# A change to a kernel

A Trainium2 kernel in raw Bass. Each change is traced through the code before it is run; then its result is given, and at the end why.

## The inputs

From the reference program:

~~~python
D_MODEL = 1024
BATCH = 1
SEQ = 256
DEPTH = 1
MEM_LEN = 256
EPS = 1e-5
NEG = -1e30
RET_HEADS = 4
RET_DK = 64
RET_DV = 128
RET_CHUNK = 128
MOBA_HEADS = 8
MOBA_HD = 64
MOBA_BLOCK = 256
MOBA_TOPK = 3
MOBA_QCHUNK = 32
MEM_HEADS = 4
MEM_HD = 128
N_BRANCH = 3
N_EXPERTS = 32
TOP_K = 4
D_FF = D_MODEL
SWIGLU_LIMIT = 7.0
SWIGLU_ALPHA = 1.702
MOE_BLOCK = 256
RET_Q = RET_HEADS * RET_DK
RET_V = RET_HEADS * RET_DV
MOBA_W = MOBA_HEADS * MOBA_HD
MEM_W = MEM_HEADS * MEM_HD
IN_SPLITS = (RET_Q, RET_Q, RET_V, RET_V, MOBA_W, MOBA_W, MOBA_W, MEM_W, N_BRANCH * D_MODEL)
D_IN = sum(IN_SPLITS)
SPLIT_POINTS = tuple(int(v) for v in np.cumsum(IN_SPLITS)[:-1])
kernel_name = "hybrid_retention_moba_memory_moe"
_drawn_inputs = setup_inputs
def setup_inputs(seed: int = 0) -> dict:
    key = jax.random.key(seed)
    ks = jax.random.split(key, 24)
    f32 = jnp.float32
    def nrm(k, shape, fan_in):
        return jax.random.normal(k, shape, f32) * (fan_in ** -0.5)
    def gain(k, shape):
        return 1.0 + 0.02 * jax.random.normal(k, shape, f32)
    L = DEPTH
    return {
        "x": jax.random.normal(ks[0], (BATCH, SEQ, D_MODEL), f32),
        "mem": jax.random.normal(ks[1], (BATCH, MEM_LEN, D_MODEL), f32),
        "g_mix": gain(ks[2], (L, D_MODEL)),
        "w_in": nrm(ks[3], (L, D_MODEL, D_IN), D_MODEL),
        "b_gate": 0.01 * jax.random.normal(ks[4], (L, N_BRANCH * D_MODEL), f32),
        "g_ret_out": gain(ks[5], (L, RET_DV)),
        "g_moba_q": gain(ks[6], (L, MOBA_HD)),
        "g_moba_k": gain(ks[7], (L, MOBA_HD)),
        "g_mem": gain(ks[8], (L, D_MODEL)),
        "w_mem_kv": nrm(ks[9], (L, D_MODEL, 2 * MEM_W), D_MODEL),
        "g_mem_q": gain(ks[10], (L, MEM_HD)),
        "g_mem_k": gain(ks[11], (L, MEM_HD)),
        "w_br_ret": nrm(ks[12], (L, RET_V, D_MODEL), RET_V),
        "w_br_moba": nrm(ks[13], (L, MOBA_W, D_MODEL), MOBA_W),
        "w_br_mem": nrm(ks[14], (L, MEM_W, D_MODEL), MEM_W),
        "w_out": nrm(ks[15], (L, D_MODEL, D_MODEL), D_MODEL),
        "g_ffn": gain(ks[16], (L, D_MODEL)),
        "w_router": nrm(ks[17], (L, D_MODEL, N_EXPERTS), D_MODEL),
        "b_router": 0.01 * jax.random.normal(ks[18], (L, N_EXPERTS), f32),
        "w_mlp1": nrm(ks[19], (L, N_EXPERTS, D_MODEL, 2 * D_FF), D_MODEL),
        "b_mlp1": 0.01 * jax.random.normal(ks[20], (L, N_EXPERTS, 2 * D_FF), f32),
        "w_mlp2": nrm(ks[21], (L, N_EXPERTS, D_FF, D_MODEL), D_FF),
        "b_mlp2": 0.01 * jax.random.normal(ks[22], (L, N_EXPERTS, D_MODEL), f32),
    }
def setup_inputs(seed=0):
    import zlib
    import numpy as np
    out = dict(_drawn_inputs(seed))
    spreads = {}
    factors = {'b_gate': 3.87,
     'g_moba_q': 11.473,
     'g_moba_k': 2.851,
     'g_mem': 4.56,
     'g_mem_q': 2.995,
     'g_mem_k': 2.812,
     'b_mlp1': 21.599,
     'b_mlp2': 24.789,
     'g_ret_out': 5.028,
     'b_router': 3.814,
     'g_ffn': 2.829}
    for name, (base, spread) in spreads.items():
        noise = np.random.default_rng([zlib.crc32(name.encode()), seed]).standard_normal(out[name].shape)
        drawn = base * np.exp(spread * noise) if base else spread * noise
        out[name] = __import__('jax').numpy.asarray(drawn.astype(out[name].dtype))
    for name, factor in factors.items():
        out[name] = (out[name] * factor).astype(out[name].dtype)
    return out
~~~

## The kernel

This version passes the check below. Parts that the changes do not touch are left out, as marked.

~~~python
import concourse.bass as bass
from concourse import mybir
from contextlib import ExitStack
F32 = mybir.dt.float32
F32R = mybir.dt.float32r
I32 = mybir.dt.int32
U32 = mybir.dt.uint32
ALU = mybir.AluOpType
ACT = mybir.ActivationFunctionType
AX = mybir.AxisListType
P = 128
S = 256
TT = S // P
D = 1024
KC = D // P
# ... lines 16 to 19 left out
NE = 32
# ... lines 21 to 23 left out
SL = 64
# ... lines 25 to 29 left out
BRANCH_ORDER = [(n, br) for n in range(2) for br in ("moba", "ret", "mem")]
# ... lines 31 to 35 left out
UNITS = [(g, hk) for g, (_, kc) in enumerate(GROUPS) for hk in range(kc // 4)]
N_MIX = len(UNITS)
# ... lines 38 to 40 left out
SPLIT_UNITS = [m for m, (g, _) in enumerate(UNITS) if GROUPS[g][0] not in NATIVE_GROUPS]
# ... lines 42 to 46 left out
W1U, W2U = 8, 4
IU = W1U + W2U
Q_GROUPS = ["rqk", "mq", "mk", "cq", "ck"]
# ... lines 50 to 54 left out
        units = [m for m in SPLIT_UNITS if UNITS[m][0] == g]
# ... lines 56 to 100 left out
LATE = [("cnt",), ("off",), ("tabT",), ("tab",)] + [("b2", t, n) for t in range(TT) for n in range(2)]
END = IU
LATE_PE = {(0, 2): [("tab",)], (0, END): LATE[4:6], (1, 0): [LATE[6]], (1, 1): [LATE[7]]}
LATE_DVE = {(0, 0): [("tab",)], (0, END): LATE[4:6], (1, 0): LATE[6:8]}
# ... lines 105 to 143 left out
def build(nc, a, out):
    ctx = ExitStack()
    with ctx:
        def sem(name):
            return ctx.enter_context(nc.semaphore(name))
        def sb(name, shape, dt=F32, scope=ctx):
            return scope.enter_context(nc.sbuf_tensor(name, shape, dt))
        first = ExitStack()
# ... lines 152 to 154 left out
        first = ExitStack()
# ... lines 156 to 158 left out
        X = sb("X", [P, TT, D])
        first = ExitStack()
# ... lines 161 to 163 left out
        first = ExitStack()
        mTl = sb("mTl", [P, KC, S], F32R, scope=first)
        first.close()
        hx = sb("hx", [P, TT, D])
        first = ExitStack()
        mTh = sb("mTh", [P, KC, S], F32R, scope=first)
        first.close()
        mT = sb("mT", [P, KC, S])
        misc = sb("misc", [P, MISC])
        ident, before, ones, slotn = (misc[:, i * P:(i + 1) * P] for i in range(4))
# ... lines 174 to 197 left out
        MG = sb("MG", [P, TT, NE])
        rt = sb("rt", [NE, 96])
        selw = sb("selw", [NE, 2, MAX_ITEMS])
        tabT = sb("tabT", [NE, 2, S])
        PG = sb("PG", [P, 2, TT, MAX_ITEMS])
        posi, gi = PG[:, 0, :, :], PG[:, 1, :, :]
# ... lines 204 to 213 left out
        V = {g: sb(f"V_{g}", [P, TT, 512], scope=mix) for g in ("rv", "cv", "mv", "rg")}
# ... lines 215 to 217 left out
        PT = [PTs[:, i * 512:(i + 1) * 512] for i in range(4)]
# ... lines 219 to 225 left out
        sq = gates[:, 0, 0:D]
        rgs = mem[:, 1, :].rearrange("p (t n) -> p t n", t=TT)
        tmp = V["rv"]
        hTf = PTs[:, :].rearrange("p (k s) -> p k s", s=S)
        y = hx
# ... lines 231 to 233 left out
        first = ExitStack()
        mix_hi.append(sb(f"mix_hi{MIX_HL}", [P, 2048], F32R, scope=first))
        first.close()
        hi_raw.append(sb(f"hi_raw{MIX_HL}", [P, 2048]))
# ... lines 238 to 255 stand in the diff
        banks = [PS[:, i * 512:(i + 1) * 512] for i in range(8)]
        pair = [PS[:, i * 1024:(i + 1) * 1024].rearrange("p (t n) -> p t n", t=TT) for i in range(2)]
        def bank(key):
            return banks[4 + TASKS[key] % 4]
        raw_in = [sem(f"raw_in{i}") for i in range(MIX_RING)]
        ring_in = [sem(f"ring_in{i}") for i in range(IU)]
        x_half = [sem(f"x_half{t}") for t in range(TT)]
        mem_in, const_in, table_in, bcast_in, b1_in, b2_in = (sem(n) for n in ("mem_in", "const_in", "table_in", "bcast_in", "b1_in", "b2_in"))
        unit_used = sem("unit_used")
# ... lines 265 to 275 left out
        y_done = sem("y_done")
        x2_done = sem("x2_done")
        silu_done = sem("silu_done")
        xt_done = sem("xt_done")
        row0_done, logits_done = sem("row0_done"), sem("logits_done")
# ... lines 281 to 287 stand in the diff
        bias_in = [sem(f"bias_in{i}") for i in range(2)]
        rout = sem("rout")
        rexp = sem("rexp")
# ... lines 291 to 300 stand in the diff
        yc = sem("yc")
        sc_pe, sc_add = sem("sc_pe"), sem("sc_add")
        out_dma = sem("out_dma")
# ... lines 304 to 307 left out
        def mix_high_part(m):
            return mix_hi[HI_SLOT[SPLIT_UNITS.index(m)]]
        def in_sbuf(eng, key):
            n = TASKS[key]
            eng.wait_ge(bank_read[n % 4], n // 4 + 1)
        def late_in_sbuf(eng, key):
# ... lines 314 to 324 stand in the diff
        block = ctx.enter_context(nc.Block())
        @block.sync
        def _(sp):
            for t in range(TT):
                sp.dma_start(X[:, t, :], a["x"][0, t * P:(t + 1) * P, :]).then_inc(x_half[t], 16)
# ... lines 330 to 340 left out
            for m, (g, hk) in enumerate(UNITS):
                if m >= MIX_RING:
                    sp.wait_ge(unit_used, m - MIX_RING + 1)
                sp.dma_start(raw[m % MIX_RING][:, :].rearrange("p (k n) -> p k n", k=4),
                             mixer_source(g, hk)).then_inc(raw_in[m % MIX_RING], 16)
                if m == 1:
                    sp.dma_start(mem[:, :, :], a["mem"].rearrange("o (t p) d -> p (o t) d", p=P)).then_inc(mem_in, 16)
            def mixer_left(u):
                if u == 0:
                    sp.wait_ge(silu_done, 2)
                elif u <= 3:
                    sp.wait_ge(unit_used, UNITS_DONE[GI["out0"] - 1])
                elif u == 4:
                    sp.wait_ge(y_done, 4)
                elif u <= 8:
# ... lines 356 to 391 stand in the diff
        def _(pool):
            def load_router(pool):
                pool.dma_start(gffn[:, :], a["g_ffn"][0:1, :].to_broadcast([P, D])).then_inc(bcast_in, 16)
                pool.dma_start(brt[:, :], a["b_router"][0:1, :].to_broadcast([P, NE])).then_inc(bcast_in, 16)
                pool.dma_start(wr[:, :, :], a["w_router"][0].rearrange("(k p) e -> p k e", p=P)).then_inc(bcast_in, 16)
            pool.wait_ge(unit_used, 4)
# ... lines 398 to 408 left out
            pool.memset(b1s[64:P, :].bitcast(F32), 0.0).then_inc(zeroed, 1)
            pool.wait_ge(silu_done, 2)
            pool.wait_ge(y_done, 4)
# ... lines 412 to 422 stand in the diff
            act.dma_start(gains[:, :], a["gains"]).then_inc(const_in, 16)
            def roots(name, count, n):
                i = NORMS.index(name)
# ... lines 426 to 428 left out
                act.activation(stat[:, 1, 16 * i:16 * i + count], stat[:, 0, 16 * i:16 * i + count], ACT.Sqrt,
                               bias=eps, scale=1.0 / n).then_inc(sd_done, 1)
            def row_squares(name, src):
                i = NORMS.index(name)
# ... lines 433 to 440 left out
            def mix_high(m):
                k = SPLIT_UNITS.index(m)
                act.wait_ge(raw_in[m % MIX_RING], 16 * (m // MIX_RING + 1))
                if HI_LAST[k] is not None:
                    act.wait_ge(unit_used, SPLIT_UNITS[HI_LAST[k]] + 1)
# ... lines 446 to 448 left out
                act.activation(mix_high_part(m)[:, :], raw[m % MIX_RING][:, :], ACT.Copy).then_inc(wh_done, 1)
# ... lines 450 to 462 left out
            for step in STEPS:
# ... lines 464 to 493 left out
                else:
# ... lines 495 to 513 left out
                    elif kind == "pT":
# ... lines 515 to 519 left out
                        act.activation(PT[h % 4][:, 0:n], b[:, 0:n], ACT.Copy).then_inc(read_sem(key), 1)
# ... lines 521 to 525 left out
                    elif kind == "yT":
                        n, t = key[1:]
                        act.wait_ge(task_done, TASKS[key] + 1)
                        act.activation(hTh[:, 4 * n:4 * n + 4, t * P:(t + 1) * P], b.rearrange("p (c s) -> p c s", s=P),
                                       ACT.Copy).then_inc(part_high, 1)
                    elif kind == "xT":
                        t, kk = key[1:]
                        act.wait_ge(task_done, TASKS[key] + 1)
                        if t == 0:
                            for c in range(4):
                                ins = act.activation(mT[:, 4 * kk + c, t * P:(t + 1) * P], b[:, c * P:(c + 1) * P], ACT.Copy,
                                                     scale=fcol[:, 4 * kk + c:4 * kk + c + 1])
                            ins.then_inc(read_sem(key), 1)
                        if (t, kk) == (1, 1):
# ... lines 540 to 548 stand in the diff
                            act.activation(e4[:, t, :], v8[:, t, 0:4], ACT.Exp, bias=nv[:, t:t + 1],
                                           accum_out=se[:, t:t + 1]).then_inc(rexp, 1)
# ... lines 551 to 555 left out
                if step == ("group", "br_mem1"):
                    load_table(ACT.Sqrt, 1)
                    act.wait_ge(b1_in, 32)
                    act.activation(b1s[0:64, :], b1raw, ACT.Copy).then_inc(b1h, 1)
                for n, t in {("half", "out0"): [(0, 0), (0, 1)], ("group", "out1"): [(1, 0)], ("half", "out1"): [(1, 1)]}.get(step, []):
                    act.wait_ge(x2_done, TT * n + t + 1)
# ... lines 562 to 605 stand in the diff
                ins.then_inc(s, 1)
                dve.wait_ge(s, value)
            def reciprocal_roots(name, count):
                i = NORMS.index(name)
                dve.wait_ge(sd_done, i + 1)
                linked(dve.reciprocal(stat[:, 2, 16 * i:16 * i + count], stat[:, 1, 16 * i:16 * i + count]), rs_done, i + 1)
                return stat[:, 2, 16 * i:16 * i + count]
            def row_norm(i, src, dst):
                r = reciprocal_roots(NORMS[i], TT)
                for t in range(TT):
# ... lines 616 to 622 stand in the diff
                k = SPLIT_UNITS.index(m)
                dve.wait_ge(wh_done, k + 1)
                dve.tensor_tensor(rest[m % MIX_RING][:, :], raw[m % MIX_RING][:, :], mix_high_part(m)[:, :].bitcast(F32), ALU.subtract)\
                    .then_inc(wl_done, 1)
            dve.memset(spare[:, :], 1.0).then_inc(warm, 1)
            row_norm(0, X, hx)
            dve.wait_ge(const_in, 16 * N_CONST)
            for step in STEPS:
# ... lines 631 to 633 left out
                if step[0] in ("group", "half"):
# ... lines 635 to 644 left out
                    if g == "rqk":
                        dve.wait_ge(unit_used, UNITS_DONE[GI[g]])
                        dve.tensor_copy(tq[0][:, :, :], P2).then_inc(free, 1)
                    elif g in ("mq", "mk", "cq", "ck"):
# ... lines 649 to 651 left out
                        dve.tensor_reduce(stat[:, 0, 16 * i:16 * i + TT * heads], sq.rearrange("p (g d) -> p g d", d=hd),
                                          AX.X, ALU.add).then_inc(ss_done, 1)
# ... lines 654 to 673 left out
                    elif g.startswith("br_"):
# ... lines 675 to 682 left out
                        else:
                            linked(dve.tensor_tensor(tmp[:, :, :], P2, gates[:, :, col:col + 512], ALU.mult), free, GI[g] // 2 + 1)
                            k = 2 * n + (br == BRANCH_ORDER[-1][1]) + 1
                            if k % 2:
                                first = f"br_{BRANCH_ORDER[0][1]}{n}"
                                dve.wait_ge(pair_sem(first), GI[first] // 2 + 1)
                            linked(dve.tensor_tensor(y[:, :, half], y[:, :, half], tmp[:, :, :], ALU.add), y_done, k)
                    elif g.startswith("out"):
                        n = int(g[-1])
                        half = slice(512 * n, 512 * n + 512)
                        rows = {("half", "out0"): [0, 1], ("group", "out1"): [0], ("half", "out1"): [1]}.get(step, [])
# ... lines 694 to 806 left out
                elif kind == "pos":
# ... lines 808 to 818 left out
                    dve.tensor_scalar(nv[:, :], v8[:, :, 0], -1.0, None, ALU.mult).then_inc(rout, 1)
                    dve.wait_ge(rout, RI["mi1"])
                    linked(dve.tensor_copy(i8f[:, :, :], i8[:, :, :]), rout, RI["if"])
                    for t in range(TT):
                        dve.tensor_tensor(oh[:, t, :, :], iota32.rearrange("p (o e) -> p o e", o=1).to_broadcast([P, 4, NE]),
                                          i8f[:, t, 0:4].rearrange("p (k o) -> p k o", o=1).to_broadcast([P, 4, NE]),
                                          ALU.is_equal).then_inc(rout, 1)
                    dve.wait_ge(rout, RI["oh1"])
                    for t in range(TT):
                        dve.tensor_reduce(MG[:, t, :], oh[:, t, :, :].rearrange("p k e -> p e k"), AX.X, ALU.add).then_inc(rout, 1)
                    dve.wait_ge(task_done, TASKS[key] + 1)
                    dve.scalar_tensor_tensor(posm, b[:, 0:TT * NE].rearrange("p (t e) -> p t e", t=TT), 1.0,
                                             MG[:, :, :], ALU.add, ALU.mult).then_inc(done, 1)
                    in_sbuf(dve, key)
                    dve.tensor_scalar(posm, posm, -1.0, None, ALU.add).then_inc(rout, 1)
# ... lines 834 to 839 left out
                    linked(dve.tensor_tensor(e4[:, :, :], e4[:, :, :],
                                             se[:, TT:2 * TT].rearrange("p (t o) -> p t o", o=1).to_broadcast([P, TT, 4]), ALU.mult),
                           rout, RI["w4"])
                    for t in range(TT):
                        dve.tensor_tensor(ohw[:, t, :, :], oh[:, t, :, :],
                                          e4[:, t, :].rearrange("p (k o) -> p k o", o=1).to_broadcast([P, 4, NE]),
                                          ALU.mult).then_inc(rout, 1)
                    dve.wait_ge(rout, RI["ow1"])
                    for t in range(TT):
# ... lines 849 to 859 stand in the diff
                if kind == "cnt":
                    dve.wait_ge(late_done, LATE.index(key) + 1)
                    dve.tensor_copy(rt[:, 0:1], b[0:NE, 0:1]).then_inc(done, 1)
                    late_in_sbuf(dve, key)
                    dve.wait_ge(rout, RI["g1"])
                    linked(dve.tensor_scalar(rt[:, 1:4], thresholds[0:NE, :], rt[:, 0:1], None, ALU.is_lt), rout, RI["g3"])
                    linked(dve.tensor_reduce(rt[:, 4:5], rt[:, 1:4], AX.X, ALU.add), rout, RI["n"])
                elif kind == "tabT":
                    dve.wait_ge(late_done, LATE.index(key) + 1)
                    dve.tensor_copy(tabT[:, :, :], b[0:NE, :].rearrange("p (a s) -> p a s", a=2)).then_inc(done, 1)
                elif kind == "off":
                    dve.wait_ge(late_done, LATE.index(key) + 1)
                    linked(dve.tensor_copy(rt[:, 5:6], b[0:NE, 0:1]), rout, RI["off"])
                    dve.tensor_copy(items[0:1, MAX_ITEMS:MAX_ITEMS + 1], b[0:1, 2:3]).then_inc(done, 1)
                    linked(dve.tensor_scalar(rt[:, 6:9], iota32[0:NE, 0:3], rt[:, 5:6], None, ALU.add), rout, RI["offr"])
                    sel = [rt[:, 16 + 16 * r:32 + 16 * r] for r in range(3)]
                    for r in range(3):
                        dve.tensor_scalar(sel[r], iota32[0:NE, 0:16], rt[:, 6 + r:7 + r], rt[:, 1 + r:2 + r], ALU.is_equal, ALU.mult)\
                            .then_inc(rout, 1)
                    dve.wait_ge(rout, RI["s3"])
                    linked(dve.tensor_tensor(selw[:, 0, NE:], sel[0], sel[1], ALU.add), rout, RI["t1"])
                    linked(dve.tensor_tensor(selw[:, 0, NE:], selw[:, 0, NE:], sel[2], ALU.add), rout, RI["t2"])
                    linked(dve.scalar_tensor_tensor(selw[:, 1, NE:], sel[1], 2.0, sel[0], ALU.mult, ALU.add), rout, RI["u1"])
                    linked(dve.scalar_tensor_tensor(selw[:, 1, NE:], sel[2], 3.0, selw[:, 1, NE:], ALU.mult, ALU.add), rout, RI["u2"])
                    dve.tensor_scalar(selw[:, 1, NE:], selw[:, 1, NE:], -float(SL), None, ALU.mult).then_inc(rout, 1)
                    dve.tensor_copy(selw[:, 0, 0:NE], ident[0:NE, 0:NE]).then_inc(rout, 1)
                    dve.memset(selw[:, 1, 0:NE], 0.0).then_inc(rout, 1)
                elif kind == "tab":
                    dve.wait_ge(late_done, LATE.index(key) + 1)
                    m = MAX_ITEMS - NE
                    dve.tensor_copy(posi[:, :, NE:], b[:, 0:2 * m].rearrange("p (t j) -> p t j", t=TT)).then_inc(rout, 1)
                    dve.tensor_copy(gi[:, :, NE:], b[:, 2 * m:4 * m].rearrange("p (t j) -> p t j", t=TT)).then_inc(rout, 1)
                    dve.tensor_copy(bsel[:, NE:], b[0:64, 4 * m:5 * m]).then_inc(rout, 1)
                    dve.tensor_copy(items[0:1, 0:NE], iota32[0:1, :]).then_inc(rout, 1)
                    dve.tensor_copy(items[0:1, NE:MAX_ITEMS], b[0:1, 5 * m:6 * m]).then_inc(done, 1)
                elif kind == "b2":
                    t, n = key[1:]
# ... lines 897 to 914 stand in the diff
                dve.wait_ge(swi, 4 * j + 2)
# ... lines 916 to 926 stand in the diff
            dve.wait_ge(rout, RI["bsel"])
            body(1)
# ... lines 929 to 943 stand in the diff
                for _ in range(count):
                    pe.transpose(pair[GI["out1"] % 2][:, 0, 0:P], ident, ident)
            unit = 0
            for step in STEPS:
                if step[0] == "split":
                    continue
                if step[0] in ("group", "half"):
# ... lines 951 to 970 left out
                    units = list(range(kc // 4))
# ... lines 972 to 976 left out
                    for t, hk in order:
# ... lines 978 to 983 left out
                        for kk in range(4):
                            k = 4 * hk + kk
                            rows = slice(t * P, (t + 1) * P)
                            if g in NATIVE_GROUPS:
                                mm = pe.matmul(pair[gi_ % 2][:, t, :], src[:, k, rows], w[:, kk, :], start=(k == 0), stop=(k == kc - 1))
                            else:
# ... lines 990 to 993 left out
                                mm = pe.matmul(pair[gi_ % 2][:, t, :], parts[1][:, k, rows], wh, start=False, stop=(k == kc - 1))
# ... lines 995 to 1005 left out
                def transposes(src, rows=P, blocks=4):
                    for c in range(blocks):
                        mm = pe.transpose(b[0:P, c * P:(c + 1) * P], src(c), ident)
                    return mm
                if kind == "hT":
# ... lines 1011 to 1013 left out
                    mm = transposes(lambda c: (hx, mem)[s][:, t, (4 * kk + c) * P:(4 * kk + c + 1) * P])
                elif kind == "qT":
                    g, t = key[1:]
                    pe.wait_ge(pair_sem(g), GI[g] // 2 + 1)
                    mm = transposes(lambda c: tq[Q_GROUPS.index(g) % 2][:, t, c * P:(c + 1) * P])
# ... lines 1019 to 1048 left out
                elif kind == "pT":
# ... lines 1050 to 1052 left out
                    mm = transposes(lambda c: probs[h % 4][:, order[c][0] * S + order[c][1] * P:order[c][0] * S + (order[c][1] + 1) * P],
                                    blocks=len(order))
                elif kind == "pv":
# ... lines 1056 to 1061 left out
                    for c, (it, jt) in enumerate(order):
                        last = c + 1 == len(order) or order[c + 1][0] != it
                        mm = pe.matmul(b[:, it * hd:(it + 1) * hd], PT[h % 4][:, c * P:(c + 1) * P], V[vg][:, jt, hh * hd:(hh + 1) * hd],
                                       start=(jt == 0), stop=last)
                elif kind == "oT":
# ... lines 1067 to 1073 left out
                    mm = transposes(lambda c: o[br][:, t, c * P:(c + 1) * P])
                elif kind == "yT":
                    nn, t = key[1:]
                    pe.wait_ge(y_done, 2 * nn + 2)
                    mm = transposes(lambda c: y[:, t, nn * 512 + c * P:nn * 512 + (c + 1) * P])
                elif kind == "xT":
                    t, kk = key[1:]
                    pe.wait_ge(x2_done, TT * kk + t + 1)
                    mm = transposes(lambda c: X[:, t, (4 * kk + c) * P:(4 * kk + c + 1) * P])
                elif kind == "pos":
# ... lines 1084 to 1086 left out
                    mm = pe.matmul(b[:, NE:2 * NE], before, MG[:, 1, :], start=False, stop=True)
                mm.then_inc(task_done, 1)
                if key == ("xT", TT - 1, 1):
                    for kk in range(2):
                        for t in range(TT):
# ... lines 1092 to 1098 left out
                            if kk == 1:
                                lm.then_inc(logits_done, 1)
                    keep_warm(28)
            def late_task(key):
                kind, b, n = key[0], late_bank(key), LATE.index(key)
                if n >= 2:
                    pe.wait_ge(late_read[n % 2], n // 2)
                if kind == "cnt":
                    for t in range(TT):
                        mm = pe.matmul(b[0:NE, 0:1], MG[:, t, :], ones[:, 0:1], start=(t == 0), stop=(t == 1))
                elif kind == "tabT":
                    pe.wait_ge(rout, RI["g1"])
                    for t in range(TT):
                        pe.transpose(b[0:NE, t * P:(t + 1) * P], posm[:, t, :], ident)
                        mm = pe.transpose(b[0:NE, S + t * P:S + (t + 1) * P], G[:, t, :], ident)
                elif kind == "off":
                    pe.wait_ge(rout, RI["n"])
                    pe.matmul(b[0:NE, 0:1], before[0:NE, 0:NE], rt[:, 4:5], start=True, stop=True)
                    mm = pe.matmul(b[0:1, 2:3], ones[0:NE, 0:1], rt[:, 4:5], start=True, stop=True)
                elif kind == "tab":
                    pe.wait_ge(rout, RI["sz"])
                    late_in_sbuf(pe, ("tabT",))
                    m = MAX_ITEMS - NE
                    for t in range(TT):
                        rows = slice(t * P, (t + 1) * P)
                        pe.matmul(b[:, t * m:(t + 1) * m], tabT[:, 0, rows], selw[:, 0, NE:], start=True, stop=False)
                        pe.matmul(b[:, t * m:(t + 1) * m], ones[0:NE, :], selw[:, 1, NE:], start=False, stop=True)
                        pe.matmul(b[:, (2 + t) * m:(3 + t) * m], tabT[:, 1, rows], selw[:, 0, NE:], start=True, stop=True)
                    pe.matmul(b[0:64, 4 * m:5 * m], twice, selw[:, 0, NE:], start=True, stop=True)
                    mm = pe.matmul(b[0:1, 5 * m:6 * m], iotap[0:NE, :], selw[:, 0, NE:], start=True, stop=True)
                elif kind == "b2":
                    t, nn = key[1:]
                    pe.wait_ge(b2_in, 32)
                    mm = pe.matmul(b, tabT[:, 1, t * P:(t + 1) * P], b2s[:, nn * 512:nn * 512 + 512], start=True, stop=True)
# ... lines 1133 to 1252 stand in the diff
           w_br_mem, w_out, g_ffn, w_router, b_router, w_mlp1, b_mlp1, w_mlp2, b_mlp2):
    import numpy as np
    import concourse.bacc as bacc
# ... lines 1256 to 1259 left out
    cols = [arrays[n][0].reshape(KC, P).T for n in ("g_mix", "g_mem", "g_ffn")]
# ... lines 1261 to 1271 left out
~~~

## The check

Each version is built for the chip and then run in the instruction-level simulator with its race detector on. The run must end, and the outputs must be finite and agree with the reference within bounds. A version can fail by a data race, a semaphore race, a deadlock, NaN or inf, wrong values, a read of memory that it has not written, or a refusal by the build. The simulator fills memory that was never written with NaN and refuses most reads of bytes that still belong to an earlier tile.

## Change 1, to the kernel above

~~~diff
--- before.py
+++ after.py
@@ -238,18 +238,18 @@
         ring = [merge_raw[3]] + merge_raw[0:3] + [merge_raw[4]] + raw + hi_raw
         XG = sb("XG", [P, KC, SL])
         AT = sb("AT", [P, KC, SL])
-        Y, Y2 = sb("Y", [P, 512]), sb("Y2", [P, 512])
-        sb("unused", [P, 2048])
-        xth = sb("xth", [P, TT, D], F32R)
+        Y = sb("Y", [P, 512])
+        R = sb("R", [P, 512])
+        gate_raw = [sb(f"gate_raw{i}", [P, 2048]) for i in range(2)]
         b1s = sb("b1s", [P, FF2], F32R)
-        xtl = sb("xtl", [P, TT, D], F32R)
-        SG = sb("SG", [P, TT, 2 * SL], F32R)
+        prob_raw = sb("prob_raw", [P, 2048])
+        SG = sb("SG", [P, TT, SL])
         SS = sb("SS", [P, TT, 2 * SL])
         ST = sb("ST", [P, S])
-        SS2 = sb("SS2", [P, TT, 2 * SL])
-        STL = sb("STL", [P, 2 * S])
         BL = sb("BL", [P, 4, SL], F32R)
-        slotw = sb("slotw", [P, 1])
+        sb("b2_and_alibi", [P, 2048 + 1536 - 128 - 3 * 256])
+        low_raw = sb("low_raw", [P, 2048])
+        early = gate_raw + [prob_raw, low_raw, mT[:, :, :].rearrange("p k s -> p (k s)")]
         hview = hT[:, :, :].rearrange("p k s -> p (k s)")
         glu, lin, sig, act_t = (hview[:, i * 512:(i + 1) * 512] for i in range(4))
         PS = ctx.enter_context(nc.psum_tensor("PS", [P, 4096], F32))
@@ -281,7 +281,6 @@
         late_done = sem("late_done")
         late_read = [sem(f"late_read{i}") for i in range(2)]
         warm = sem("warm")
-        xh_done, xl_done = sem("xh_done"), sem("xl_done")
         wh_done, wl_done = sem("wh_done"), sem("wl_done")
         hTh_done, hTl_done = sem("hTh_done"), sem("hTl_done")
         part_high = sem("part_high")
@@ -291,10 +290,11 @@
         b1h, b1l = sem("b1h"), sem("b1l")
         zeroed = sem("zeroed")
         up_used, down_used = sem("up_used"), sem("down_used")
+        early_in = [sem(f"early_in{i}") for i in range(len(early))]
         sg_done = sem("sg_done")
         ss_mat = sem("ss_mat")
-        st_pe, st_act, slw = sem("st_pe"), sem("st_act"), sem("slw")
-        ga_pe, xg = sem("ga_pe"), sem("xg")
+        st_pe, st_act = sem("st_pe"), sem("st_act")
+        ga_pe, rows_act, xt_pe, xg = sem("ga_pe"), sem("rows_act"), sem("xt_pe"), sem("xg")
         swi = sem("swi")
         sgm = sem("sgm")
         tr_pe, at = sem("tr_pe"), sem("at")
@@ -314,11 +314,17 @@
             n = LATE.index(key)
             eng.wait_ge(late_read[n % 2], n // 2 + 1)
         def late_bank(key):
-            return banks[4 + LATE.index(key) % 2]
+            return banks[6 + LATE.index(key) % 2]
         def read_sem(key):
             return bank_read[TASKS[key] % 4]
         def pair_sem(g):
             return pair_free[GI[g] % 2]
+        def weight_tile(j, u):
+            if isinstance(j, int) and j == 1 and u < len(early):
+                return early[u], early_in[u], 16
+            return ring[u], ring_in[u], 16 * (j + 1 if isinstance(j, int) and j < 2 or u >= len(early) else j)
+        def scatter_bank(t, n):
+            return banks[(7, 3, 2, 6)[2 * t + n]]
         def number_of_items(eng):
             late_in_sbuf(eng, ("off",))
             return eng.value_load(items[0:1, MAX_ITEMS:MAX_ITEMS + 1], min_val=0, max_val=MAX_ITEMS - NE - 1) + NE
@@ -356,36 +362,57 @@
                     sp.wait_ge(unit_used, N_MIX - MIX_RING + (u - 5) + 1)
                 else:
                     sp.wait_ge(unit_used, max(m for m in SPLIT_UNITS if HI_SLOT[SPLIT_UNITS.index(m)] == u - 9) + 1)
+            def early_left(u):
+                if u <= 1:
+                    sp.wait_ge(y_done, 4)
+                elif u == 2:
+                    sp.wait_ge(b1l, 1)
+                elif u == 3:
+                    sp.wait_ge(unit_used, N_MIX)
+                else:
+                    sp.wait_ge(logits_done, TT)
             w1, w2 = a["w_mlp1"][0], a["w_mlp2"][0]
-            def load_w1(j, e):
-                for u in range(W1U):
+            def load_w1(j, e, units=range(W1U)):
+                for u in units:
                     if isinstance(j, int) and j == 0:
                         mixer_left(u)
+                    elif isinstance(j, int) and j == 1 and u < len(early):
+                        early_left(u)
+                    elif isinstance(j, int) and j == 2 and u < len(early):
+                        sp.wait_ge(up_used, u + 1)
                     else:
                         sp.wait_ge(up_used, W1U * (j - 1) + u + 1)
-                    sp.dma_start(ring[u][:, :], w1[e, u * P:(u + 1) * P, :].rearrange("e p n -> p (e n)")).then_inc(ring_in[u], 16)
+                    tile, landed, _ = weight_tile(j, u)
+                    sp.dma_start(tile[:, :], w1[e, u * P:(u + 1) * P, :].rearrange("e p n -> p (e n)")).then_inc(landed, 16)
             def load_w2(j, e):
                 for v in range(W2U):
                     if isinstance(j, int) and j == 0:
                         mixer_left(W1U + v)
                     else:
                         sp.wait_ge(down_used, W2U * (j - 1) + v + 1)
-                    sp.dma_start(ring[W1U + v][:, :].rearrange("p (k n) -> p k n", k=2),
-                                 w2[e, 2 * v * P:(2 * v + 2) * P, :].rearrange("e (k p) n -> p (e k) n", p=P))\
-                        .then_inc(ring_in[W1U + v], 16)
-            load_w1(0, slice(0, 1))
-            load_w2(0, slice(0, 1))
-            load_w1(1, slice(1, 2))
+                    tile, landed, _ = weight_tile(j, W1U + v)
+                    sp.dma_start(tile[:, :].rearrange("p (k n) -> p k n", k=2),
+                                 w2[e, 2 * v * P:(2 * v + 2) * P, :].rearrange("e (k p) n -> p (e k) n", p=P)).then_inc(landed, 16)
+            first, second, third = slice(0, 1), slice(1, 2), slice(2, 3)
+            load_w1(0, first, range(5))
+            load_w1(1, second, range(3))
+            load_w1(0, first, range(5, W1U))
+            load_w2(0, first)
+            load_w1(1, second, range(3, len(early)))
+            load_w1(2, third, range(len(early)))
+            load_w1(1, second, range(len(early), W1U))
+            load_w1(2, third, range(len(early), W1U))
+            load_w2(1, second)
             def expert(j):
                 return bass.ds(sp.value_load(items[0:1, bass.ds(j, 1)], min_val=0, max_val=NE - 1), 1)
             late_in_sbuf(sp, ("tab",))
             n_items = number_of_items(sp)
-            with sp.Fori(2, n_items) as j:
+            with sp.Fori(3, n_items) as j:
                 load_w1(j, expert(j))
                 load_w2(j - 1, expert(j - 1))
             load_w2(n_items - 1, expert(n_items - 1))
             for i, (n, t) in enumerate([(n, t) for t in range(TT) for n in range(2)]):
-                sp.wait_ge(sc_add, 4 * (n_items - 2) + (i + 1))
+                sp.wait_ge(sc_add, 4 * (n_items - 1) + (i + 1))
                 sp.dma_start(out[0, t * P:(t + 1) * P, 512 * n:512 * n + 512], X[:, t, 512 * n:512 * n + 512]).then_inc(out_dma, 16)
             sp.wait_ge(out_dma, 16 * 4)
         @block.gpsimd
@@ -412,11 +439,6 @@
             pool.wait_ge(b1l, 1)
             pool.wait_ge(zeroed, 1)
             pool.memset(BL[:, :].bitcast(F32), 0.0).then_inc(zeroed, 1)
-            for t in range(TT):
-                pool.wait_ge(xh_done, t + 1)
-                if t:
-                    pool.wait_ge(xl_done, t)
-                pool.tensor_tensor(xtl[:, t, :], hx[:, t, :], xth[:, t, :].bitcast(F32), ALU.subtract).then_inc(xl_done, 1)
         @block.scalar
         def _(act):
             act.dma_start(misc[:, :], a["misc"]).then_inc(const_in, 16)
@@ -540,9 +562,6 @@
                             act.wait_ge(ss_done, sum(SUMS))
                             roots("x2", TT, D)
                             load_table(ACT.Exp, 2)
-                            for i in range(TT):
-                                act.wait_ge(xt_done, i + 1)
-                                act.activation(xth[:, i, :], hx[:, i, :], ACT.Copy).then_inc(xh_done, 1)
                     elif kind == "pos":
                         act.wait_ge(rout, RI["nv"])
                         for t in range(TT):
@@ -562,44 +581,36 @@
                     act.wait_ge(sq_done, sum(SQUARES[:-1]) + TT * n + t)
                     act.activation(y[:, t, 512 * n:512 * n + 512], X[:, t, 512 * n:512 * n + 512], ACT.Square,
                                    accum_out=stat[:, 1, 8 + TT * n + t:9 + TT * n + t]).then_inc(sq_done, 1)
-            def gathered(i):
+            def gathered_rows(i):
                 act.wait_ge(ga_pe, i + 1)
-                act.activation(XG[:, :, :], banks[6].rearrange("p (k s) -> p k s", s=SL), ACT.Copy).then_inc(xg, 1)
+                act.activation(R[:, :], banks[3], ACT.Copy).then_inc(rows_act, 1)
             def output_rows(i):
                 act.wait_ge(down_used, W2U * (i + 1))
                 act.activation(Y[:, :], banks[2], ACT.Copy).then_inc(yc, 1)
             def scatter_matrix(i):
-                act.activation(ST[:, :], banks[7][:, 0:S], ACT.Copy).then_inc(st_act, 1)
+                act.wait_ge(st_pe, i + 1)
+                act.activation(ST[:, :], banks[6][:, 0:S], ACT.Copy).then_inc(st_act, 1)
             def activations(j):
                 act.wait_ge(tr_pe, j + 1)
                 act.activation(AT[:, :, :].rearrange("p (h c) s -> p h c s", h=2),
-                               banks[3].rearrange("p (c h s) -> p h c s", h=2, s=SL), ACT.Copy).then_inc(at, 1)
+                               banks[5].rearrange("p (c h s) -> p h c s", h=2, s=SL), ACT.Copy).then_inc(at, 1)
             def body(j):
-                later = not isinstance(j, int)
-                if later:
-                    output_rows(j - 2)
-                act.wait_ge(st_pe, j + 1)
-                if later:
-                    scatter_matrix(j - 2)
-                if later or j >= 1:
-                    act.wait_ge(swi, 4 * j)
-                act.activation(slotw[:, :], banks[7][:, S:S + 1], ACT.Copy).then_inc(slw, 1)
+                later = not isinstance(j, int) or j >= 1
                 act.wait_ge(swi, 4 * j + 1)
                 act.activation(sig, glu, ACT.Sigmoid, scale=ALPHA).then_inc(sgm, 1)
-                gathered(j + 1)
+                gathered_rows(j + 1)
+                if later:
+                    output_rows(j - 1)
+                    scatter_matrix(j - 1)
                 activations(j)
-            gathered(0)
+            gathered_rows(0)
             body(0)
             body(1)
             n_items = number_of_items(act)
             with act.Fori(2, n_items) as j:
                 body(j)
-            j = n_items
-            output_rows(j - 2)
-            act.wait_ge(st_pe, j + 1)
-            act.activation(STL[:, :], banks[7], ACT.Copy).then_inc(st_act, 1)
-            act.wait_ge(down_used, W2U * j)
-            act.activation(Y2[:, :], banks[0], ACT.Copy).then_inc(yc, 1)
+            scatter_matrix(n_items - 1)
+            output_rows(n_items - 1)
         @block.vector
         def _(dve):
             def linked(ins, s, value):
@@ -616,7 +627,7 @@
                     dve.tensor_scalar(dst[:, t, :], src[:, t, :], r[:, t:t + 1], None, ALU.mult).then_inc(hx_done, 1)
             def gather_matrix(i):
                 for t in range(TT):
-                    dve.tensor_scalar(SG[:, t, :], slotn, posi[:, t, bass.ds(i, 1)], None, ALU.is_equal).then_inc(sg_done, 1)
+                    dve.tensor_scalar(SG[:, t, :], slotn[:, 0:SL], posi[:, t, bass.ds(i, 1)], None, ALU.is_equal).then_inc(sg_done, 1)
                 dve.tensor_scalar(BL[0:64, 0:4:3, :], ones[0:64, 0:2 * SL].rearrange("p (a s) -> p a s", a=2), bsel[:, bass.ds(i, 1)],
                                   None, ALU.mult).then_inc(sg_done, 1)
             def mix_low(m):
@@ -849,11 +860,16 @@
                         dve.tensor_reduce(G[:, t, :], ohw[:, t, :, :].rearrange("p k e -> p e k"), AX.X, ALU.add).then_inc(rout, 1)
             def scatter_matrix(i):
                 for t in range(TT):
-                    dve.tensor_scalar(SS[:, t, :], slotn, posi[:, t, bass.ds(i, 1)], None, ALU.is_equal).then_inc(ss_mat, 1)
+                    dve.tensor_scalar(SS[:, t, :], slotn, posi[:, t, bass.ds(i, 1)], gi[:, t, bass.ds(i, 1)],
+                                      ALU.is_equal, ALU.mult).then_inc(ss_mat, 1)
+            def gathered(i):
+                dve.wait_ge(xt_pe, i + 1)
+                dve.tensor_copy(XG[:, :, :].rearrange("p (h c) s -> p h c s", h=2),
+                                banks[4].rearrange("p (c h s) -> p h c s", h=2, s=SL)).then_inc(xg, 1)
             def add(i, q):
                 t, n = q // 2, q % 2
                 dve.wait_ge(sc_pe, 4 * i + (q + 1))
-                dve.tensor_tensor(X[:, t, 512 * n:512 * n + 512], X[:, t, 512 * n:512 * n + 512], banks[4 + n], ALU.add)\
+                dve.tensor_tensor(X[:, t, 512 * n:512 * n + 512], X[:, t, 512 * n:512 * n + 512], scatter_bank(t, n), ALU.add)\
                     .then_inc(sc_add, 1)
             def late_task(key):
                 kind, b, done = key[0], late_bank(key), late_read[LATE.index(key) % 2]
@@ -897,18 +913,17 @@
                     dve.wait_ge(late_done, LATE.index(key) + 1)
                     dve.tensor_tensor(X[:, t, 512 * n:512 * n + 512], X[:, t, 512 * n:512 * n + 512], b, ALU.add).then_inc(done, 1)
             def body(j):
-                later = not isinstance(j, int)
-                if later:
-                    dve.wait_ge(st_pe, j)
-                    scatter_matrix(j - 2)
+                looped = not isinstance(j, int)
+                if looped:
+                    for q in range(4):
+                        add(j - 2, q)
                 else:
                     for key in LATE_DVE.get((j, 0), []):
                         late_task(key)
-                dve.wait_ge(st_pe, j + 1)
+                dve.wait_ge(up_used, W1U * j + 1)
+                if looped or j >= 1:
+                    scatter_matrix(j - 1)
                 gather_matrix(j + 1)
-                if later:
-                    for q in range(4):
-                        add(j - 2, q)
                 dve.wait_ge(up_used, W1U * (j + 1))
                 dve.tensor_scalar(glu, PS[:, 0:1024:2], LIMIT, None, ALU.min).then_inc(swi, 1)
                 dve.tensor_scalar(lin, PS[:, 1:1024:2], LIMIT, -LIMIT, ALU.min, ALU.max).then_inc(swi, 1)
@@ -916,11 +931,12 @@
                 dve.scalar_tensor_tensor(lin, lin, 1.0, glu, ALU.add, ALU.mult).then_inc(swi, 1)
                 dve.wait_ge(swi, 4 * j + 3)
                 dve.wait_ge(sgm, j + 1)
-                dve.wait_ge(slw, j + 1)
-                dve.scalar_tensor_tensor(act_t, lin, slotw[:, 0:1], sig, ALU.mult, ALU.mult).then_inc(swi, 1)
-                for key in [] if later else LATE_DVE.get((j, END), []):
+                dve.tensor_tensor(act_t, lin, sig, ALU.mult).then_inc(swi, 1)
+                for key in [] if looped else LATE_DVE.get((j, END), []):
                     late_task(key)
+                gathered(j + 1)
             late_task(("cnt",))
+            gathered(0)
             late_task(("off",))
             late_task(("tabT",))
             body(0)
@@ -929,15 +945,11 @@
             n_items = number_of_items(dve)
             with dve.Fori(2, n_items) as j:
                 body(j)
-            j = n_items
-            dve.wait_ge(st_pe, j)
-            scatter_matrix(j - 2)
-            for t in range(TT):
-                dve.tensor_scalar(SS2[:, t, :], slotn, posi[:, t, bass.ds(j - 1, 1)], None, ALU.is_equal).then_inc(ss_mat, 1)
-            for i, (n, t) in enumerate([(n, t) for t in range(TT) for n in range(2)]):
-                dve.wait_ge(sc_pe, 4 * (j - 2) + (i + 1))
-                dve.tensor_tensor(X[:, t, 512 * n:512 * n + 512], X[:, t, 512 * n:512 * n + 512], banks[3 + i], ALU.add)\
-                    .then_inc(sc_add, 1)
+            dve.wait_ge(st_pe, n_items - 1)
+            scatter_matrix(n_items - 1)
+            for i in (n_items - 2, n_items - 1):
+                for q in range(4):
+                    add(i, q)
         @block.tensor
         def _(pe):
             def keep_warm(count):
@@ -1133,120 +1145,105 @@
                 mm.then_inc(late_done, 1)
             def gather(i):
                 pe.wait_ge(sg_done, 3 * (i + 1))
-                if isinstance(i, int) and i == 0:
-                    pe.wait_ge(xl_done, TT)
-                for k in range(KC):
-                    for part, xt in enumerate((xth, xtl)):
-                        for t in range(TT):
-                            mm = pe.matmul(banks[6][:, k * SL:(k + 1) * SL], xt[:, t, k * P:(k + 1) * P], SG[:, t, 0:SL],
-                                           start=(part == 0 and t == 0), stop=(part == 1 and t == 1))
+                for t in range(TT):
+                    for n in range(2):
+                        mm = pe.matmul(banks[3][n * SL:(n + 1) * SL, :], SG[:, t, :], hx[:, t, n * 512:(n + 1) * 512],
+                                       start=(t == 0), stop=(t == 1))
                 mm.then_inc(ga_pe, 1)
-            def biases(j):
+            def token_transposes(i):
+                pe.wait_ge(rows_act, i + 1)
+                for c in range(4):
+                    mm = pe.transpose(banks[4][:, c * P:(c + 1) * P], R[:, c * P:(c + 1) * P], ident)
+                mm.then_inc(xt_pe, 1)
+            def biases(i):
                 for n in range(2):
                     pe.matmul(banks[n], BL[:, 0:2, :].rearrange("p a s -> p (a s)"), b1s[:, n * 512:(n + 1) * 512],
                               start=True, stop=False)
                     pe.matmul(banks[n], BL[:, 2:4, :].rearrange("p a s -> p (a s)"), b1s[:, D + n * 512:D + (n + 1) * 512],
                               start=False, stop=False)
             def up(j, u):
-                pe.wait_ge(ring_in[u], 16 * (j + 1))
+                tile, landed, count = weight_tile(j, u)
+                pe.wait_ge(landed, count)
                 for n in range(2):
                     for h in range(2):
                         mm = pe.matmul(PS[h * SL:(h + 1) * SL, n * 512:(n + 1) * 512], XG[:, u, :],
-                                       ring[u][:, h * D + n * 512:h * D + (n + 1) * 512], start=False, stop=(u == W1U - 1))
+                                       tile[:, h * D + n * 512:h * D + (n + 1) * 512], start=False, stop=(u == W1U - 1))
                 mm.then_inc(up_used, 1)
-            def down(j, v, out):
-                pe.wait_ge(ring_in[W1U + v], 16 * (j + 1))
+            def down(j, v):
+                tile, landed, count = weight_tile(j, W1U + v)
+                pe.wait_ge(landed, count)
                 for c in range(2):
                     for n in range(2):
-                        mm = pe.matmul(out[n * SL:(n + 1) * SL, :], AT[:, 2 * v + c, :],
-                                       ring[W1U + v][:, c * D + n * 512:c * D + (n + 1) * 512],
+                        mm = pe.matmul(banks[2][n * SL:(n + 1) * SL, :], AT[:, 2 * v + c, :],
+                                       tile[:, c * D + n * 512:c * D + (n + 1) * 512],
                                        start=(v == 0 and c == 0), stop=(v == W2U - 1 and c == 1))
                 mm.then_inc(down_used, 1)
-            def scatter(i, t):
-                if t:
-                    pe.wait_ge(sc_add, 4 * i + 2)
-                for n in range(2):
-                    rows = slice(n * SL, (n + 1) * SL)
-                    pe.matmul(banks[4 + n], ST[rows, t * P:(t + 1) * P], Y[rows, :], start=True, stop=True).then_inc(sc_pe, 1)
+            def scatter_transposes(i):
+                pe.wait_ge(ss_mat, 2 * (i + 1))
+                for t in range(TT):
+                    mm = pe.transpose(banks[6][:, t * P:(t + 1) * P], SS[:, t, :], ident)
+                mm.then_inc(st_pe, 1)
+            def scatter(i):
+                pe.wait_ge(yc, i + 1)
+                pe.wait_ge(st_act, i + 1)
+                for t in range(TT):
+                    for n in range(2):
+                        rows = slice(n * SL, (n + 1) * SL)
+                        pe.matmul(scatter_bank(t, n), ST[rows, t * P:(t + 1) * P], Y[rows, :], start=True, stop=True).then_inc(sc_pe, 1)
             def body(j):
-                later = not isinstance(j, int)
+                looped = not isinstance(j, int)
+                later = looped or j >= 1
                 pe.wait_ge(xg, j + 1)
-                if later or j >= 1:
-                    pe.wait_ge(swi, 4 * j - 2)
-                biases(j)
                 for u in range(W1U):
                     up(j, u)
-                    for key in [] if later else LATE_PE.get((j, u), []):
+                    for key in [] if looped else LATE_PE.get((j, u), []):
                         late_task(key)
-                    if u == 2:
-                        if later:
-                            pe.wait_ge(ss_mat, 2 * (j - 1))
-                            for t in range(TT):
-                                pe.transpose(banks[7][:, t * P:(t + 1) * P], SS[:, t, :], ident)
-                        for t in range(TT):
-                            mm = pe.matmul(banks[7][:, S:S + 1], SG[:, t, :].bitcast(F32), gi[:, t, bass.ds(j, 1)],
-                                           start=(t == 0), stop=(t == 1))
-                        mm.then_inc(st_pe, 1)
-                    if later and u == 4:
-                        pe.wait_ge(yc, j - 1)
-                        pe.wait_ge(st_act, j - 1)
-                        scatter(j - 2, 0)
-                    if later and u == 6:
-                        scatter(j - 2, 1)
-                pe.wait_ge(slw, j + 1)
-                if later:
+                if looped:
                     pe.wait_ge(sc_add, 4 * (j - 1))
                 gather(j + 1)
-                if not later:
+                if not looped:
                     for key in LATE_PE.get((j, END), []):
                         late_task(key)
                     if j == 1:
                         for key in LATE[-2:]:
                             late_in_sbuf(pe, key)
-                if later or j >= 1:
+                if later:
                     pe.wait_ge(at, j)
                     for v in range(W2U):
-                        down(j - 1, v, banks[2])
+                        down(j - 1, v)
+                    scatter_transposes(j - 1)
+                token_transposes(j + 1)
                 pe.wait_ge(swi, 4 * (j + 1))
                 for c in range(4):
-                    mm = pe.transpose(banks[3][:, c * P:(c + 1) * P], act_t[:, c * P:(c + 1) * P], ident)
+                    mm = pe.transpose(banks[5][:, c * P:(c + 1) * P], act_t[:, c * P:(c + 1) * P], ident)
                 mm.then_inc(tr_pe, 1)
-            pe.wait_ge(xh_done, TT)
+                biases(j + 1)
+                if later:
+                    scatter(j - 1)
+            pe.wait_ge(xt_done, TT)
             for n in range(N_TASKS - 4, N_TASKS):
                 pe.wait_ge(bank_read[n % 4], n // 4 + 1)
             late_task(("cnt",))
             keep_warm(6)
             gather(0)
-            late_task(("off",))
-            late_task(("tabT",))
+            token_transposes(0)
             pe.wait_ge(b1h, 1)
             pe.wait_ge(b1l, 1)
             pe.wait_ge(zeroed, 2)
+            biases(0)
+            late_task(("off",))
+            late_task(("tabT",))
             body(0)
             body(1)
             n_items = number_of_items(pe)
             with pe.Fori(2, n_items) as j:
                 body(j)
-            j = n_items
-            pe.wait_ge(xg, j + 1)
-            pe.wait_ge(ss_mat, 2 * j)
-            for i, matrix in enumerate((SS, SS2)):
-                for t in range(TT):
-                    mm = pe.transpose(banks[7][:, i * S + t * P:i * S + (t + 1) * P], matrix[:, t, :], ident)
-            mm.then_inc(st_pe, 1)
-            pe.wait_ge(at, j)
+            pe.wait_ge(sc_add, 4 * (n_items - 1))
+            scatter_transposes(n_items - 1)
+            pe.wait_ge(at, n_items)
             for v in range(W2U):
-                down(j - 1, v, banks[0])
-            pe.wait_ge(yc, j - 1)
-            pe.wait_ge(st_act, j - 1)
-            quarters = [(n, t) for t in range(TT) for n in range(2)]
-            for i, (n, t) in enumerate(quarters):
-                rows = slice(n * SL, (n + 1) * SL)
-                pe.matmul(banks[3 + i], STL[rows, t * P:(t + 1) * P], Y[rows, :], start=True, stop=False)
-            pe.wait_ge(yc, j)
-            for i, (n, t) in enumerate(quarters):
-                rows = slice(n * SL, (n + 1) * SL)
-                pe.matmul(banks[3 + i], STL[rows, S + t * P:S + (t + 1) * P], Y2[rows, :], start=False, stop=True).then_inc(sc_pe, 1)
+                down(n_items - 1, v)
+            scatter(n_items - 1)
 NAMES = ["x", "mem", "g_mix", "w_in", "b_gate", "g_ret_out", "g_moba_q", "g_moba_k", "g_mem", "w_mem_kv", "g_mem_q", "g_mem_k",
          "w_br_ret", "w_br_moba", "w_br_mem", "w_out", "g_ffn", "w_router", "b_router", "w_mlp1", "b_mlp1", "w_mlp2", "b_mlp2"]
 def kernel(x, mem, g_mix, w_in, b_gate, g_ret_out, g_moba_q, g_moba_k, g_mem, w_mem_kv, g_mem_q, g_mem_k, w_br_ret, w_br_moba,
~~~

### Trace

1. The diff in order.
- Buffers: `Y2`, `unused`, `xth`, `xtl`, `SS2`, `STL`, `slotw` go. `R`, `gate_raw[0..1]`, `prob_raw`, `low_raw` and a filler `b2_and_alibi` come. `SG` becomes F32 [P,2,64]. `early` lists five 2048-column tiles, the last a view of `mT`.
- Semaphores: `xh_done`, `xl_done`, `slw` go; `early_in[5]`, `rows_act`, `xt_pe` come.
- `late_bank` moves from banks 4,5 to 6,7. `weight_tile` and `scatter_bank` (7,3,2,6) are new.
- SP: w1 of expert 1, units 0-4, goes to `early`; w1 of expert 2 is preloaded; the loop starts at 3.
- Pool: the `xtl` subtraction goes.
- ACT: the `xth` copies go; `gathered_rows` (bank 3 to `R`), `output_rows`, `scatter_matrix` and `activations` (bank 5) are reordered.
- DVE: the gate is multiplied into `SS`; `gathered` copies bank 4 to `XG`; adds use `scatter_bank`.
- PE: gather puts token rows in bank 3, transposes go to bank 4, `biases(j+1)` comes early, and scatter follows in the same body.

2. Layout. `unused` + `xth` was 4096 columns, as is `gate_raw`; `b1s` keeps its place, and `prob_raw` takes that of `xtl`. Then 128+256+256+256 = 896 columns hold SG, SS, ST, BL, and the filler is 2688, so the pair spans 3584, and `low_raw` follows. Before, the same base carried 1793 columns. The mixer tiles underneath are left out, so no total can be formed. BL moves from column 1536 to 640 of this region. Its memset follows `y_done` 4 and `b1l`, so branch work is over. Whether `b2s` lies under those columns is not printed; the filler's name says b2 and alibi are what it steps over. This remains a small residual.

3. Early loads against mixer data. `early_left` waits `y_done` 4 for both gate tiles: the fourth linked add follows every product with `gates`. `prob_raw` waits `b1l`, `low_raw` waits `unit_used` N_MIX, so PE has used every mixer unit. `mT` waits `logits_done` TT; that increment follows the last router matmul for each t. The old code wrote the gate and prob places later, after `xt_done`, so another tenant between `y_done` and then would be a fault; the aliases printed are `sq` (squares before the branches), while x2 squares go to `y`. No conflicting tenant is printed.

4. Weight counts. j=0: ring, 16. j=1: u<5 gives `early_in[u]`, 16; u=5..7 and w2 give 32. j=2: u<5 gives 16*2 = 32, and ring[u] had loads 0 and 2, so 32 is right; u=6 gives 48, loads 0,1,2. j=7, u=3: 112, loads 0,2..7, seven. Reuse: load 2, u<5, waits `up_used` u+1, the last use by item 0; load 3 waits 16+u+1. One ring semaphore never has two loads in flight, as each reload waits on a use that waited on the earlier landing.

5. Can SP block? Item 0's ring is fully issued, after item 1's units 0-2, whose waits (`y_done`, `b1l`) need no expert weights. Load 1 units 5-7 wait for item 0's ups. Load 2 units 5-7 wait `up_used` 14..16, which need only load 1. `load_w2(1)` waits `down_used` 1..4, from `down(0)` in PE body(1), fed by `load_w2(0)`. SP j=3 waits ups of item 2, already issued. Experts 2 and below NE are iota entries, so the static slice agrees with `items`. No cycle.

6. Start. PE: cnt, gather(0), token transposes, biases(0), off, tabT. DVE: cnt, `gathered(0)`, off, tabT. Does `gathered(0)` precede something gather(0) needs? gather(0) needs `sg_done` 3; in the old order PE's off came after gather(0) and DVE's off waited for PE's, so the hidden `gather_matrix(0)` is earlier than off, and cnt does not contain it; it therefore precedes the late tasks. `hx` is ready by `xt_done` TT. `biases(0)` keeps the `b1h`, `b1l`, `zeroed` 2 waits. This closes.

7. Gather values. Outputs at partitions 0 and 64 of bank 3: the Trainium skill's PSUM page says `first_mm` clears the bank in the written quadrants only, so n=0 and n=1 do not disturb each other though interleaved. `R` rows are n*64+s; the transpose of block c gives column c*128+n*64+s; the view `p (c h s) -> p h c s` puts feature block 4h+c in XG. `up` reads `XG[:, u, :]`: consistent. F32 operands pair with F32.

8. Body 0 by hand. PE ups, tab after u=2, gather(1) (`sg_done` 6), b2 tasks 4 and 5 in banks 6,7, `token_transposes(1)` waits `rows_act` 2, then `swi` 4, bank 5 transposes, biases(1). DVE: tab, `up_used` 1, `gather_matrix(1)`, swi 1..4, b2, `gathered(1)`. ACT: sigmoid, `gathered_rows(1)`, `activations(0)`. Nothing waits in a ring. Is BL overwritten under biases(0)? `up_used` 1 comes after biases(0) on PE, and matmuls complete in order (TensorE page). biases(1) overwrite banks 0,1 after `swi` 4, so glu and lin have read them.

9. Body 1. PE runs b2 tasks 6,7, gather(2), then `late_in_sbuf` on both parities, down(0) in bank 2, `scatter_transposes(0)` in bank 6, `token_transposes(2)`, bank 5, biases(2), scatter(0). ACT: `gathered_rows(2)`, `output_rows(0)`, `scatter_matrix(0)`, `activations(1)`. `ss_mat` 2 is set by DVE before its `up_used` 16 wait. `scatter` waits `yc` 1 and `st_act` 1, so banks 2 and 6 are free; bank 3 was read (`rows_act` 3 waited); bank 7's late read is waited. No collision.

10. Loop j=2 and a middle j=20. PE waits `sc_add` 4(j-1), that is 4 or 76, before gather(j+1) reuses bank 3; DVE's add(j-2) opens its body and waits only for scatter(j-2) of the previous PE body. Banks 2, 6, 7 are guarded by the same wait. Overwrites: `SS` waits `up_used` 8j+1, after `scatter_transposes(j-2)`; `ST` and `Y` wait PE work after scatter(j-2); `R` waits ga_pe, after the older transposes; `AT` waits tr_pe, after down(j-1); `act_t` is rewritten after `up_used` 8(j+1), after its transposes. `XG` is rewritten after xt_pe, after up(j).

11. X on DVE. The engine page warns that a same-engine read-after-write needs a semaphore. add(i) waits sc_pe of scatter(i), which PE issued after `sc_add` covering item i-1, so the chain goes through semaphores. For i=0 the b2 adds are covered by `late_in_sbuf` in body 1.

12. Tail. DVE waits `st_pe` n-1, writes SS, adds n-2 then n-1. PE waits `sc_add` 4(n-1), transposes, `at` n, down, scatter. ACT copies ST then Y. SP waits 4(n-1)+i+1 with i=2t+n, the order of q. Totals meet at 4n.

13. Values of the gate. `SS` holds equality times `gi`; the down product is linear, so moving the factor from `act_t` to scatter is equal up to rounding. Both pointer scalars are F32. `tensor_tensor(act_t, lin, sig)` still waits `sgm`.

14. Weighing. Every printed chain closes. The riskiest access is the early DMA into `gate_raw` and `prob_raw`, closed by `y_done` 4 and `b1l` as far as printed; the hidden mixer layout and the BL move leave the doubt. The forecast is a pass, with a data race on hidden tiles the likeliest alternative.

Verdict before the run: it passes the check (chance of passing: 72 in 100).

### Result

The version passed the check. It also gave the right result on a Trainium2 chip.

## Why change 1 passed

A near version failed with a data race:

~~~text
RaceCondition: Single-core race (core 0)
WRITE(merge_raw3) without proper synchronization with prior op WRITE(merge_raw3) that updates ring_in0 to 32, but this WRITE only waited on ring_in0 >= 16. Both are SDMA packets (numbered per (queue, engine) ring, over the whole run, in the order their producers registered them): prior is packets on HWDGE queue of SP (qSPDynamicHW) engines 0,1,2,3,4,5,6,7,8,9,10,11,12,13,14,15 (#63 on engine 0); current is packets on HWDGE queue of SP (qSPDynamicHW) engines 0,1,2,3,4,5,6,7,8,9,10,11,12,13,14,15 (#75 on engine 0): same ring (engine 0), but no packet from #63 up to (not including) #75 carries DM [cut]
[cut]
~~~

From that version to this one:

~~~diff
--- before.py
+++ after.py
@@ -379,6 +379,6 @@
                     elif isinstance(j, int) and j == 1 and u < len(early):
                         early_left(u)
-                    elif u < len(early):
-                        sp.wait_ge(up_used, W1U * (j - 2) + u + 1 if isinstance(j, int) else W1U * j - (2 * W1U - u - 1))
+                    elif isinstance(j, int) and j == 2 and u < len(early):
+                        sp.wait_ge(up_used, u + 1)
                     else:
                         sp.wait_ge(up_used, W1U * (j - 1) + u + 1)
@@ -394,15 +394,19 @@
                     sp.dma_start(tile[:, :].rearrange("p (k n) -> p k n", k=2),
                                  w2[e, 2 * v * P:(2 * v + 2) * P, :].rearrange("e (k p) n -> p (e k) n", p=P)).then_inc(landed, 16)
-            first, second = slice(0, 1), slice(1, 2)
+            first, second, third = slice(0, 1), slice(1, 2), slice(2, 3)
             load_w1(0, first, range(5))
             load_w1(1, second, range(3))
             load_w1(0, first, range(5, W1U))
             load_w2(0, first)
-            load_w1(1, second, range(3, W1U))
+            load_w1(1, second, range(3, len(early)))
+            load_w1(2, third, range(len(early)))
+            load_w1(1, second, range(len(early), W1U))
+            load_w1(2, third, range(len(early), W1U))
+            load_w2(1, second)
             def expert(j):
                 return bass.ds(sp.value_load(items[0:1, bass.ds(j, 1)], min_val=0, max_val=NE - 1), 1)
             late_in_sbuf(sp, ("tab",))
             n_items = number_of_items(sp)
-            with sp.Fori(2, n_items) as j:
+            with sp.Fori(3, n_items) as j:
                 load_w1(j, expert(j))
                 load_w2(j - 1, expert(j - 1))
~~~

The weakest point is reuse of `ring[u]` for u below 5. Item 1's weights for those units sit in `early[u]`, so `ring[u]` takes load 0, load 2, load 3. Load 2 may go as soon as item 0 has used the tile, `sp.wait_ge(up_used, u + 1)`. Load 3 must wait for item 2's use: the `else` line gives 8*2+u+1, 17 for u=0. PE reaches that count only after `pe.wait_ge(landed, count)` saw `ring_in[0]` at 16*2 = 32.

The near version applied the shortened wait to every later load: for j=3, 8*3-(16-u-1) = 9 at u=0. That is item 1's use, which reads `early[0]`; PE has then seen only 16 on `ring_in[0]`, from item 0. The message says this: a write of `merge_raw3`, which is `ring[0]`, against a prior write taking `ring_in0` to 32, with only 16 waited. It names no trip, but `ring_in[0]` stands at 16 after load 0 and at 32 after load 2, and load 3 is the next write of that tile, so loads 2 and 3 are the pair.

The deciding rule comes from the code's counts. The DMA page adds that the same queue or engine does not order two DMAs; only the full completion count does. The fix confines the short wait to j == 2 and starts the loop at 3. The result also passed on the chip.

The trace in hindsight. The forecast was right. Step 4 decided it: load 3 waits 16+u+1, and one ring semaphore never has two loads in flight, which is exactly where the near version broke. Step 3 is false in "The old code wrote the gate and prob places later": `gate_raw[0]` takes the place of `unused`, which the old code bound to no name, so no late write went there; only the `xth` and `xtl` places were written after `xt_done`.

Steps 2, 3 and 6 rested in part on left-out lines: the mixer layout, the place of `b2s`, and the first gather matrix. The pass settles those doubts for the simulator, and the chip gave the right result.

To carry over. When one item's loads are diverted to extra tiles, recount for each later load which item last used the ring tile: a wait shortened for the first reload is too short for the next.
